# A change to a kernel

A Trainium2 kernel in Tile. Each change is traced through the code before it is run; then its result is given, and at the end why.

## The inputs

From the reference program:

~~~python
D_MODEL = 1024
BATCH = 1
SEQ = 256
DEPTH = 2
FOURIER_WIDTH = D_MODEL // 2
FOURIER_GROUPS = 4
CONV_WIDTH = D_MODEL // 2
CONV_KERNEL = 31
HEAD_DIM = 64
N_Q_HEADS = D_MODEL // HEAD_DIM
N_KV_HEADS = N_Q_HEADS // 4
WINDOW = 128
BLOCK = 128
ROPE_THETA = 10000.0
N_EXPERTS = 16
EXPERT_FF = D_MODEL
CAPACITY_FACTOR = 2
EPS = 1e-6
N_EVEN = (DEPTH + 1) // 2
N_ODD = DEPTH // 2
F32 = jnp.float32
DEPTH_2 = 1
GRID_W = 64
CTX_LEN = 256
N_MIX_GROUPS = 4
D_GROUP = D_MODEL // N_MIX_GROUPS
D_MIX = N_MIX_GROUPS * D_GROUP
A_HEADS = 4
A_QK = 32
A_V = D_GROUP // A_HEADS
Q_BLOCK = 128
ROPE_BASE = 10000.0
B_HEADS = 4
B_DIM = D_GROUP // B_HEADS
WIN_R = 8
WIN_C = 16
POOL_SIZES = (2, 4, 8, 16)
POOL_CH = D_GROUP // len(POOL_SIZES)
HY_CH = D_GROUP
HY_ORDER = 2
HY_SHORT = 3
HY_BANDS = 16
HY_EMB = 1 + 2 * HY_BANDS
HY_HIDDEN = 64
HY_SIN_FREQ = 1.0
HY_MIN_DECAY = math.log(1e-2) / 1.5
HY_MAX_DECAY = math.log(1e-2) / 0.3
N_EXPERT_GROUPS = 4
TOPK_GROUPS = 1
TOP_K = 2
def setup_inputs(seed=0):
    out = dict(first_inputs(seed))
    for name, value in second_inputs(seed + 1).items():
        if name != "x":
            out[name + "_2"] = value
    return out
def setup_inputs(seed=0):
    import zlib
    import numpy as np
    out = dict(_drawn_inputs(seed))
    spreads = {}
    factors = {'mix_norm_g': 8.0,
     'ffn_norm_g': 3.786,
     'conv_b': 3.47,
     'conv_ln_g': 8.0,
     'conv_ln_b': 8.0,
     'attn_sink': 8.0,
     'router_b': 8.0,
     'b_rpb_2': 34.04,
     'a_lambda_2': 3.678,
     'pool_scale_2': 2.865}
    for name, (base, spread) in spreads.items():
        noise = np.random.default_rng([zlib.crc32(name.encode()), seed]).standard_normal(out[name].shape)
        drawn = base * np.exp(spread * noise) if base else spread * noise
        out[name] = jnp.asarray(drawn.astype(out[name].dtype))
    for name, factor in factors.items():
        out[name] = (out[name] * factor).astype(out[name].dtype)
    return out
~~~

## The kernel

This version passes the check below. Parts that the changes do not touch are left out, as marked.

~~~python
import math
from contextlib import ExitStack, contextmanager
import numpy as np
import concourse.bass as bass
import concourse.tile as tile
from concourse import mybir
from concourse._compat import with_exitstack
F32 = mybir.dt.float32
BF16 = mybir.dt.bfloat16
I32 = mybir.dt.int32
U32 = mybir.dt.uint32
AF = mybir.ActivationFunctionType
# ... lines 13 to 15 left out
D = 1024
S = 256
E = 16
# ... lines 19 to 30 left out
        self.at, self.n, self.parts = {}, 0, []
# ... lines 32 to 36 left out
        self.at[name] = (self.n, w)
# ... lines 38 to 120 left out
def tap_pack(i):
# ... lines 122 to 129 left out
    p.add("ts", ks)
# ... lines 131 to 228 left out
        self.tiles = tiles
# ... lines 230 to 234 left out
        self.tiles, self.freed = {}, set()
# ... lines 236 to 259 left out
    live = [list(g) if isinstance(g, tuple) else [g, 1] for g in gens]
# ... lines 261 to 272 left out
def trunk_kernel(ctx: ExitStack, tc: tile.TileContext, I: dict, O: dict):
    nc = tc.nc
    V, A, G, T = nc.vector, nc.scalar, nc.gpsimd, nc.tensor
    keep = ctx.enter_context(tc.tile_pool(name="keep", bufs=1, reuse_waits="tile"))
    ring = ctx.enter_context(tc.tile_pool(name="ring", bufs=RING))
# ... lines 278 to 319 left out
    def by_cols(key, cs):
        for c in cs:
# ... lines 322 to 326 left out
    def experts(l, lo=0, hi=E):
# ... lines 328 to 362 left out
    for e in range(E):
# ... lines 364 to 472 left out
    def fill(n=1):
        while n and fillers:
# ... lines 475 to 478 left out
            except StopIteration:
                fillers.pop(0)
# ... lines 481 to 501 left out
        A.activation(spare, after, AF.Sqrt, scale=0.0)
# ... lines 503 to 560 left out
    def add_gated(acc, gb, b, h, pool, ss, tag, bufs=2):
# ... lines 562 to 637 left out
    def mixer0():
        L0 = l0_consts()
        with tc.tile_pool(name="m0", bufs=1, reuse_waits="tile") as wk, ExitStack() as inner:
# ... lines 641 to 652 left out
            for dst, nm, j in ((kc[:, 0], "tc", 0), (kc[:, 1], "tc", 1), (ks[:, 0], "ts", 0), (ks[:, 1], "ts", 1), (kb, "tb0", 0)):
# ... lines 654 to 696 left out
            wb = inner.enter_context(tc.tile_pool(name="m0b", bufs=1, reuse_waits="tile"))
            Y = [wb.tile([128, 512], F32, name=f"Y{f}") for f in range(4)]
            for j in range(2):
                re, im = U[j], U[2 + j]
                t = wb.tile([128, 512], F32, name="yt", bufs=2)
                V.tensor_tensor(Y[j], re, kc[:, j], op=OP.mult)
                V.tensor_tensor(t, im, ks[:, j], op=OP.mult)
                V.tensor_tensor(Y[j], Y[j], t, op=OP.subtract)
                t = wb.tile([128, 512], F32, name="yt", bufs=2)
                V.tensor_tensor(Y[2 + j], im, kb if j == 0 else kc[:, 1], op=OP.mult)
                V.tensor_tensor(t, re, ks[:, j], op=OP.mult)
                V.tensor_tensor(Y[2 + j], Y[2 + j], t, op=OP.add)
# ... lines 709 to 728 left out
            for b in range(2):
                p = bank()
                T.matmul(p, cv("ones", 0, 1), cb, start=True, stop=False)
                for f in (0, 2, 1, 3):
                    T.matmul(p, inv[:, f, b * 128:(b + 1) * 128], Y[f], start=False, stop=f == 3)
# ... lines 734 to 767 left out
            gb = gate_rows([wb.tile([128, 512], F32, name=f"Y{h}") for h in range(2)], gqs[0, 0])
# ... lines 769 to 812 left out
    def moe_ec(l, ss, side=None, last=None):
        shsc, gq = ada[l, 1], gqs[l, 1]
        with tc.tile_pool(name=f"moe{l}", bufs=1, reuse_waits="tile") as wk:
# ... lines 816 to 848 left out
            afs = [wk.tile([16, S], F32, name="hid", bufs=2) for _ in range(2)]
# ... lines 850 to 861 left out
            bd = wk.tile([128, D], F32, name="Y")[:16, :512].rearrange("p (a b) -> p a b", a=16)
# ... lines 863 to 891 left out
            for g in range(4):
                Y = wk.tile([128, D], F32, name="Y")
                gT = wk.tile([128, S], F32, name="gT")
                V.tensor_scalar(gT, cv("iota_r"), cc[:, 16 + g:17 + g], None, op0=OP.is_equal)
                for j in range(4):
# ... lines 897 to 901 left out
                    if e == E - 1:
                        table_of_roots(sg[0:1, 0:1])
                    pu = proj32(("up", l, e), lambda kt: xg[:, kt, 32 * j:32 * j + 32])
                    hid = wk.tile([128, 256], F32, name="hid", bufs=2)
                    V.tensor_tensor(hid, pu[:, :256], sg, op=OP.mult)
                    pt = bank()
                    for h in range(2):
                        T.transpose(pt[:, h * 128:(h + 1) * 128], hid[:, h * 128:(h + 1) * 128], ident)
# ... lines 910 to 912 left out
                    for q in range(4):
                        V.scalar_tensor_tensor(Y[32 * j:32 * j + 32, q * 256:(q + 1) * 256], pd[32 * q:32 * q + 32, :256],
# ... lines 915 to 923 left out
                for b in range(2):
                    for h in range(2):
                        p = bank()
                        T.matmul(p, gT[:, b * 128:(b + 1) * 128], Y[:, h * 512:(h + 1) * 512], start=True, stop=True)
# ... lines 928 to 939 left out
    def rope_setup():
# ... lines 941 to 948 left out
        cs = keep.tile([128, 2, 32], F32, name="rcos")
# ... lines 950 to 953 left out
        A.activation(cs, r, AF.Sin, scale=-1.0, bias=cv("halfpi"))
# ... lines 955 to 960 left out
        return sn, cs, maskb, idb, nsink
    def mixer1(ss, rope):
        sn, cs, maskb, idb, nsink = rope
        with tc.tile_pool(name="m1", bufs=1, reuse_waits="tile") as wk:
# ... lines 965 to 973 left out
            def rope_part(c, b, p, nh):
# ... lines 975 to 977 left out
                V.tensor_tensor(q[:, :nh].rearrange("p h u r -> p (h u) r"), p[:, :nh * 64].rearrange("p (h r) -> p h r", r=32),
                                cs[:, b][:, None, :].to_broadcast([128, 2 * nh, 32]), op=OP.mult)
# ... lines 980 to 1040 left out
            def values(k):
# ... lines 1042 to 1046 left out
                for u in range(2):
                    e = P.pop((k, u))
# ... lines 1049 to 1160 left out
    def mixer2(ss, ss2, spec, hcT, kT, va, bk, bv, lam):
        hkc, hks, hkb = spec["kc"], spec["ks"], spec["kb"]
        with tc.tile_pool(name="m2", bufs=1, reuse_waits="tile") as wk:
# ... lines 1164 to 1240 left out
            def attention_a():
# ... lines 1242 to 1266 left out
                for t in range(4):
                    softmax(scores(*steps[t]), *steps[t])
                    yield
                    attend(po, es.pop(steps[t]), va, *steps[t])
# ... lines 1271 to 1291 left out
            def attention_b():
# ... lines 1293 to 1316 left out
                for t in range(4):
# ... lines 1318 to 1320 left out
                    attend(po, es.pop(steps[t]), bv, *steps[t])
# ... lines 1322 to 1329 left out
            def short(g, j0):
                p = yield from g
                for j in range(2):
                    c = j0 + j
                    ws = vv("hsw")[:, 3 * c:3 * c + 3]
                    A.activation(hs[:, c], p[:, j], AF.Identity, bias=vv("hsb")[:, c:c + 1], scale=ws[:, 1:2])
                    V.scalar_tensor_tensor(hs[:, c, 1:], p[:, j, :255], ws[:, 0:1], hs[:, c, 1:], op0=OP.mult, op1=OP.add)
                    V.scalar_tensor_tensor(hs[:, c, :255], p[:, j, 1:], ws[:, 2:3], hs[:, c, :255], op0=OP.mult, op1=OP.add)
# ... lines 1338 to 1358 left out
            def hyena():
# ... lines 1360 to 1391 left out
                Y = yield from spectrum(tok[:, 0], 0)
# ... lines 1393 to 1395 left out
                for b in range(2):
                    for f in range(4):
                        T.matmul(p[:, b * 256:(b + 1) * 256], inv[:, f, b * 128:(b + 1) * 128], Y[f], start=f == 0, stop=f == 3)
                V.tensor_tensor(tok[:, 1], tok[:, 1], p.rearrange("p (b c) -> p b c", b=2), op=OP.mult)
                yield
                Y = yield from spectrum(tok[:, 1], 1)
                yield
                p = bank()
                for j in range(2):
                    for f in range(4):
                        T.matmul(p[:, j * 256:(j + 1) * 256], Y[f][:, j * 128:(j + 1) * 128], inv[:, f], start=f == 0, stop=f == 3)
# ... lines 1407 to 1437 left out
    def moe2(ss):
        shsc = ada[2, 1]
        with tc.tile_pool(name="moe2", bufs=1, reuse_waits="tile") as wk, ExitStack() as moe2_stack:
# ... lines 1441 to 1503 left out
            tail = []
            @contextmanager
            def in_turn():
                with ExitStack() as held:
                    if tail:
                        held.enter_context(tc.issue_after(tail[-1].ins))
                    yield
            def scatter(sT, Y, k):
                for b in range(2):
                    for h in range(2):
                        p = bank()
                        last = T.matmul(p, sT[:k, b * 128:(b + 1) * 128], Y[:k, h * 512:(h + 1) * 512], start=True, stop=True)
                        V.tensor_tensor(x[:, b, h * 512:(h + 1) * 512], x[:, b, h * 512:(h + 1) * 512], p, op=OP.add)
                return last
            def place(name, shape, t):
                n = t.get("own", "")
                return wk.tile(shape, F32, name=name + n, bufs=1 if n else 2)
            def take(cols_, t, w=64):
                m = w * len(cols_)
                oh = t["oh"] = place("oh", [128, 2, 128], {})
                xg = t["xg"] = place("xg", [128, 8, 128], {})
# ... lines 1525 to 1533 left out
                            last = T.matmul(p[:, j * 128:j * 128 + m], n[:, b, dt * 128:(dt + 1) * 128], oh[:, b, :m], start=b == 0, stop=b == 1)
                    for j in range(4):
                        dt = 4 * d4 + j
                        if j % 2:
                            A.activation(xg[:, dt, :m], p[:, j * 128:j * 128 + m], AF.Identity,
                                         bias=shsc[:, 0, dt:dt + 1], scale=shsc[:, 1, dt:dt + 1])
                        else:
                            V.tensor_scalar(xg[:, dt, :m], p[:, j * 128:j * 128 + m], shsc[:, 1, dt:dt + 1],
                                            shsc[:, 0, dt:dt + 1], op0=OP.mult, op1=OP.add)
                return last
            dram = moe2_stack.enter_context(tc.tile_pool(name="rows2", bufs=1, space=bass.MemoryType.DRAM))
            table = dram.tile([S + 1, D], F32, name="rows")
            G.dma_start(table[0:S].rearrange("(b p) d -> p b d", p=128), n)
            G.memset(fg[0:1], 0.0)
            G.dma_start(table[S:S + 1], fg[0:1])
            G.dma_start(fg, bass.AP(tensor=g_.tensor, offset=g_.offset, ap=[[0, 128], [1, D]]))
            names_ = small.tile([128, 2], F32, name="rown", bufs=1)
            V.tensor_scalar(names_, cv("iota_c"), -float(S), None, op0=OP.add)
            def ask(cols_, t, w=64):
                m = w * len(cols_)
                oh = place("oh", [128, 2, 128], {})
                it = cv("iota_r")[:, :w]
                for b in range(2):
                    for i, (sl, _) in enumerate(cols_):
                        V.tensor_scalar(oh[:, b, w * i:w * i + w], it, sl[:, b:b + 1], None, op0=OP.is_equal)
                p = bank()
                for b in range(2):
                    last = T.matmul(p[:m, 0:1], oh[:, b, :m], names_[:, b:b + 1], start=b == 0, stop=b == 1)
                at_f = small.tile([128, 1], F32, name="atf")
                at_i = small.tile([128, 1], I32, name="ati")
                V.tensor_scalar(at_f[:m], p[:m, 0:1], float(S), None, op0=OP.add)
                V.tensor_copy(at_i[:m], at_f[:m])
                t["rows"] = place("xt", [128, D], {})
                G.indirect_dma_start(t["rows"][:m], None, table, bass.IndirectOffsetOnAxis(at_i[:m, 0:1], 0))
                return last
            def receive(t):
                xg = t["xg"] = place("xg", [128, 8, 128], {})
                for d4 in range(2):
                    p = bank()
                    for j in range(4):
                        dt = 4 * d4 + j
                        last = T.transpose(p[:, j * 128:(j + 1) * 128], t["rows"][:, dt * 128:(dt + 1) * 128], ident)
                    for j in range(4):
                        dt = 4 * d4 + j
                        if j % 2:
                            A.activation(xg[:, dt], p[:, j * 128:(j + 1) * 128], AF.Identity,
                                         bias=shsc[:, 0, dt:dt + 1], scale=shsc[:, 1, dt:dt + 1])
                        else:
                            V.tensor_scalar(xg[:, dt], p[:, j * 128:(j + 1) * 128], shsc[:, 1, dt:dt + 1],
                                            shsc[:, 0, dt:dt + 1], op0=OP.mult, op1=OP.add)
                return last
            def way_back(cols_, t, w=64):
                m = w * len(cols_)
                og, sT = place("ohg", [128, 2, 128], {}), place("sT", [128, S], t)
                t["sT"] = sT
                it = cv("iota_r")[:, :w]
                for b in range(2):
                    for i, (sl, gt) in enumerate(cols_):
                        t["last"] = V.tensor_scalar(og[:, b, w * i:w * i + w], it, sl[:, b:b + 1], gt[:, b:b + 1],
                                            op0=OP.is_equal, op1=OP.mult)
                p = bank()
                for b in range(2):
                    last = T.transpose(p[:m, b * 128:(b + 1) * 128], og[:, b, :m], ident)
                A.copy(sT[:m], p[:m, :256])
                return last
            def mlp(e, t, i, get=None):
                c, xg, last = slice(64 * i, 64 * i + 64), t["xg"], None
                rows = [slice(64 * h, 64 * h + 64) for h in range(2)]
                weights = get or (lambda nm: [st.get(((nm, e), k)) for k in range(2)])
                def up(nm):
                    w = weights(nm)
                    p = bank("u", 3)
                    for kt in range(8):
                        for h in range(2):
                            last = T.matmul(p[rows[h], :256], xg[:, kt, c], w[kt // 4][:, kt % 4, h * 256:(h + 1) * 256], start=kt == 0, stop=kt == 7)
                    if get is None:
                        free((nm, e), 2)
                    return p, last
                pg, last = up("w1")
                sg = wk.tile([128, 256], F32, name="sg", bufs=2)
                A.activation(sg, pg[:, :256], AF.Silu)
                yield last
                pu, last = up("w3")
                hid = wk.tile([128, 256], F32, name="hid", bufs=2)
                V.tensor_tensor(hid, pu[:, :256], sg, op=OP.mult)
                yield last
                pt = bank()
                for j in range(2):
                    last = T.transpose(pt[:, j * 128:(j + 1) * 128], hid[:, j * 128:(j + 1) * 128], ident)
                hidT = wk.tile([128, 2, 128], F32, name="hidT", bufs=2)
                A.copy(hidT, pt[:, :256])
                if e is None:
                    table_of_roots(hidT[0:1, 0, 0:1])
                yield last
                w = weights("w2")
                pd = bank()
                for kt in range(4):
                    for h in range(2):
                        last = T.matmul(pd[rows[h]], hidT[:, kt % 2, rows[kt // 2]], w[kt // 2][:, kt % 2, h * 512:(h + 1) * 512], start=kt == 0, stop=kt == 3)
                if get is None:
                    free(("w2", e), 2)
                gq2 = gqs[2, 1]
                if "Y" not in t:
                    t["Y"] = place("Y", [128, D], t)
                for h in range(2):
                    V.tensor_tensor(t["Y"][c, h * 512:(h + 1) * 512], pd[rows[h]], gq2[rows[h]], op=OP.mult)
                yield last
            keys = wk.tile([128, 3, 16], F32, name="keys")
            top = small.tile([128, 8], F32, name="top")
            at = wk.tile([128, 8], F32, name="jobat")
            jk = wk.tile([128, 8], F32, name="jobk")
            je = wk.tile([128, 8], F32, name="jobe")
            ji = wk.tile([1, 16], I32, name="jobi")
            def job_slots(j):
                rs = small.tile([128, 2, 2], F32, name="jobrs")
                oe = small.tile([128, 16], F32, name="em")
                both_ = wk.tile([128, 2, 2, 16], F32, name="jobsel")
                V.tensor_scalar(oe, cv("iota_r")[:, :16], je[:, j:j + 1], None, op0=OP.is_equal)
                for k, src in enumerate((rank, gates)):
                    V.tensor_tensor(both_[:, k], src, oe[:, None, :].to_broadcast([128, 2, 16]), op=OP.mult)
                    V.tensor_reduce(rs[:, k], both_[:, k], axis=AX.X, op=OP.add)
                V.tensor_scalar(rs[:, 0], rs[:, 0], jk[:, j:j + 1], None, op0=OP.subtract)
                return [(rs[:, 0], rs[:, 1])]
            def job_weights(j):
                e = nc.values_load(ji[0:1, j:j + 1], engines=(mybir.EngineType.SP,), min_val=0, max_val=15,
                                   skip_runtime_bounds_check_because="held between 0 and 15 above")
                def load(nm):
                    t = ring.tile([128, 2 * SLOT], F32, name="w")
                    v = I[f"moe_{nm}_2"].rearrange("e p i k n -> p e (i k n)")
                    nc.sync.dma_start(t, v[:, bass.ds(e, 1)].rearrange("p e n -> p (e n)"))
                    return [w.rearrange("p (a b) -> p a b", a=2 if nm == "w2" else 4) for w in (t[:, :SLOT], t[:, SLOT:])]
# ... lines 1665 to 1671 stand in the diff
                run(mlp(None, t, 0, ws))
                scatter(t["sT"], t["Y"], 64)
            def jobs(j=1):
                if j == JOBS:
                    return
                with tc.If(n_jobs > j):
                    job(j)
                    jobs(j + 1)
            def both_of(e0):
                return [(rank[:, :, e], gates[:, :, e]) for e in (e0, e0 + 1)]
            banks.close()
            pair_ps.append(ctx.enter_context(tc.tile_pool(name="ps2", bufs=5, space=PSUM)))
            ts = {0: {}}
            take(both_of(0), ts[0])
            way_back(both_of(0), ts[0])
            queue_behind.append(ts[0]["last"])
            fill(99)
            for k in range(3):
                V.scalar_tensor_tensor(keys[:, k], cnt, 64.5 + 64 * k, cv("iota_r")[:, 256 - 48 + 16 * k:256 - 32 + 16 * k], op0=OP.is_gt, op1=OP.mult)
            V.max(top, keys.rearrange("p k e -> p (k e)"))
            V.tensor_scalar(at, top, 0.0, None, op0=OP.is_gt)
            V.tensor_reduce(jk[:, 0:1], at, axis=AX.X, op=OP.add)
            V.tensor_copy(ji[:, 8:9], jk[0:1, 0:1])
            V.tensor_scalar(je, top, 224.0, None, op0=OP.is_ge)
            V.scalar_tensor_tensor(jk, top, 240.0, je, op0=OP.is_ge, op1=OP.add)
            V.tensor_scalar(je, top, -208.0, None, op0=OP.add)
            V.scalar_tensor_tensor(je, jk, -16.0, je, op0=OP.mult, op1=OP.add)
            V.tensor_scalar(je, je, 0.0, 15.0, op0=OP.max, op1=OP.min)
            V.tensor_scalar(jk, jk, 64.0, 64.0, op0=OP.mult, op1=OP.add)
            V.tensor_copy(ji[:, 0:8], je[0:1])
            n_jobs = nc.values_load(ji[0:1, 8:9], engines=ENGINES + (mybir.EngineType.SP,), min_val=0, max_val=JOBS,
                                    skip_runtime_bounds_check_because="a count of keys")
            prev = iter(())
            def turn_of(f):
                with in_turn():
                    last = f()
                if last is not None:
                    tail.append(last)
            first_job = job_slots(0)
# ... lines 1711 to 1741 stand in the diff
                    sums(ssf, b, h, x)
                    (V if b else G).tensor_tensor(n[:, b, hs], x[:, b, hs], fg[:, hs], op=OP.mult)
            r = rstd(ssf)
            for b in range(2):
                for h in range(2):
                    hs = slice(h * 512, (h + 1) * 512)
                    if h:
                        A.activation(n[:, b, hs], n[:, b, hs], AF.Copy, scale=r[:, b:b + 1])
                    else:
                        V.tensor_scalar(n[:, b, hs], n[:, b, hs], r[:, b:b + 1], None, op0=OP.mult)
                    (nc.sync if h else A).dma_start(O["out"].rearrange("o (b p) d -> p (o b) d", p=128)[:, b, hs], n[:, b, hs])
    spec = dict(kc=keep.tile([128, 2, 512], F32, name="hkc"), ks=keep.tile([128, 2, 512], F32, name="hks"),
                kb=keep.tile([128, 512], F32, name="hkb"))
    a10 = ada_first(1, 0)
    ss = mixer0()
    fill_until(lambda: (0, 1) in ada)
    fl = []
    def filter_part(n):
        def f(wk):
            if not fl:
                fl.append(filters(spec))
            for _ in range(n):
                next(fl[0])
        return f
    ss = moe_ec(0, ss, {2: filter_part(1), 3: filter_part(1), 4: filter_part(2), 5: filter_part(1)})
    fillers.extend([part(a10, 4), ada_first(1, 1), ada_second(0)])
    rope = rope_setup()
    ss = mixer1(ss, rope)
    with tc.tile_pool(name="pre2", bufs=1, reuse_waits="tile") as pre:
        hcT = pre.tile([128, 8, S], F32, name="hcT")
        kT = pre.tile([128, 2, 512], F32, name="kT")
        va = pre.tile([128, 4, 256], F32, name="va")
        bk = pre.tile([128, 2, 512], F32, name="bk")
        bv = pre.tile([128, 4, 256], F32, name="bv")
        lam = pre.tile([128, 1], F32, name="lam")
        cx = {}
        def context_norm(wk):
            minus_lambda(lam)
            c = cx[0] = hcT.rearrange("p k s -> p (k s)").rearrange("p (b d) -> p b d", b=2)
            G.dma_start(c, I["ctx_2"].rearrange("o (b p) d -> p (o b) d", p=128))
            scale_rows(c, c, rstd(all_sums(c)))
        def context_turn(wk):
            modulate(hcT, turn(cx[0]), ada["ctx"])
        def context_a(wk):
            run(to(kT[:, :, :256], feat(hcT, "k", 0)))
            run(to(va[:, 0:2], toks(hcT, "k", 256)))
        def context_b(wk):
            run(to(bk[:, :, :256], feat(hcT, 2, 0)))
            run(to(bv[:, 0:2], toks(hcT, 2, 256)))
        ss2 = small.tile([128, 2, 2], F32, name="ss2")
        ss = moe_ec(1, ss, {2: context_norm, 3: context_turn, 13: context_a, 14: context_b}, ss2)
        fillers.append(ada_second(1))
        ss = mixer2(ss, ss2, spec, hcT, kT, va, bk, bv, lam)
    moe2(ss)
def host_arrays(i):
    a = {k: np.ascontiguousarray(i[k]) for k in _BIG}
    a.update(weight_slots(i))
    vp = vec_pack(i)
    a["vec"] = vp.array()
    a["cst"] = main_consts().array()
    a["pos"] = cols(i["positions"][0], 2)
    tp, fw = tap_pack(i), filter_pack(i)
    a["tpc"] = tp.array()
    a["flfw"] = np.stack([filter_consts().array(SLOT), fw.array(SLOT)], 1)[:, :, None]
    a["l0c"] = l0_consts().array()
    a["dft"] = dft_consts().array(SLOT)
    a["pool"] = pool_consts().array(SLOT)
    a["masks"] = window_masks()
    a["wbias"] = window_layout(i["b_rpb_2"][0])
    return a, {"vec_pack": vp, "tp_pack": tp, "fw_pack": fw}
_BIG = ["x", "ada_b", "final_norm_g", "ctx_2", "ada_b_2", "final_g_2"]
def kernel(**inputs):
    import concourse.bacc as _bacc
    from concourse.bass_utils import run_bass_kernel_spmd as _run
    nc = _bacc.Bacc("TRN2", target_bir_lowering=False, num_devices=1)
    arrays, packs = host_arrays({k: np.asarray(v) for k, v in inputs.items()})
    ins, sent = dict(packs), {}
    for name, a in arrays.items():
        sent[f"in_{name}_dram"] = a
        ins[name] = nc.dram_tensor(f"in_{name}_dram", a.shape, mybir.dt.from_np(a.dtype), kind="ExternalInput").ap()
# ... lines 1822 to 1826 left out
~~~

## The check

Each version is built for the chip and then run in the instruction-level simulator with its race detector on. The run must end, and the outputs must be finite and agree with the reference within bounds. A version can fail by a data race, a semaphore race, a deadlock, NaN or inf, wrong values, a read of memory that it has not written, or a refusal by the build. The simulator fills memory that was never written with NaN and refuses most reads of bytes that still belong to an earlier tile. Tile gives a tile its slot at its first write; tiles of one tag take their slots in the order in which the code first writes them, while other ready work may be reordered; a deadlock over slots is found when the kernel is built.

## Change 1, to the kernel above

~~~diff
--- before.py
+++ after.py
@@ -1665,7 +1665,7 @@
                 ws = {nm: load(nm) for nm in ("w1", "w3", "w2")}
                 return lambda nm: ws[nm]
             def job(j):
-                ws, t = job_weights(j), {}
+                ws, t = job_weights(j), dict(own="j")
                 cs = job_slots(j)
                 take(cs, t)
                 way_back(cs, t)
@@ -1711,31 +1711,32 @@
             for e in range(E + 1):
                 cur = mlp(e, ts[e // 2], e % 2) if e < E else mlp(None, ts[E // 2], 0, first_ws)
                 if e % 2 == 0 and e < E:
-                    t2 = ts[e // 2 + 1] = dict(own="" if e + 2 < E else "z")
+                    t2 = ts[e // 2 + 1] = {}
                     cs = both_of(e + 2) if e + 2 < E else first_job
                 for k, g in enumerate((cur, prev, cur, prev)):
                     turn_of(lambda: next(g, None))
                     if k == 0 and e % 2 == 0 and e + 2 < E:
                         turn_of(lambda: ask(cs, t2))
+                    if k == 0 and e % 2 == 1:
+                        if e > 1:
+                            t = ts.pop(e // 2 - 1)
+                            turn_of(lambda: scatter(t["sT"], t["Y"], 128))
+                        turn_of(lambda: way_back(cs, t2))
                     if k == 2 and e % 2 == 1 and e + 1 < E:
                         turn_of(lambda: receive(t2))
                 if e % 2 == 0 and e < E:
                     if e + 2 == E:
                         turn_of(lambda: take(cs, t2))
-                    if e:
-                        t = ts.pop(e // 2 - 1)
-                        turn_of(lambda: scatter(t["sT"], t["Y"], 128))
-                    turn_of(lambda: way_back(cs, t2))
                     if e + 2 == E:
                         first_ws = job_weights(0)
                 prev = cur
             turn_of(lambda: next(prev))
-            t = ts.pop(E // 2 - 1)
-            turn_of(lambda: scatter(t["sT"], t["Y"], 128))
             turn_of(lambda: next(prev))
             jobs()
-            t = ts.pop(E // 2)
-            scatter(t["sT"], t["Y"], 64)
+            tail.clear()
+            for k in (E // 2 - 1, E // 2):
+                t = ts.pop(k)
+                turn_of(lambda: scatter(t["sT"], t["Y"], 64 if k == E // 2 else 128))
             for b in range(2):
                 for h in range(2):
                     hs = slice(h * 512, (h + 1) * 512)
~~~

### Trace

1. The diff, hunk by hunk.
 - `job(j)`: `t` becomes `dict(own="j")`, so `place` gives tags `sTj` and `Yj` in `wk` with `bufs=1`, in place of `sT` and `Y` with `bufs=2`.
 - Loop head: `t2` loses `own="z"` on the last pair; ts[8] now uses tags `sT` and `Y`.
 - After the k == 0 turn, odd e: `scatter` of pair e//2-1 if e > 1, then `way_back(cs, t2)`. The same calls leave the end of even e.
 - Tail: the scatter of ts[7] moves from before `jobs()` to after it; `tail.clear()` is added; ts[7] and ts[8] are scattered through `turn_of` with k of 128 and 64.

2. Space. `place` adds the suffix only for `sT` and `Y`; every other call passes `{}`. The z pair took S * 4 = 1024 bytes and D * 4 = 4096 bytes per partition, one buffer each. The j pair takes the same 1024 and 4096. The growth is zero.

3. When is each Y finished? `mlp(e)` yields after w1 (iteration e, k=0), after w3 (k=2), after the transposes (iteration e+1, k=1) and after w2 with the Y write (iteration e+1, k=3). So ts[0]["Y"] gets rows 0:64 at e=1, k=3 and rows 64:128 at e=2, k=3. The first new scatter comes at e=3, k=0, with e//2-1 = 0. Both halves are written. Middle: e=9 pops pair 3, whose second half came from `mlp(7)` at e=8, k=3. Last: e=15 pops pair 6, from `mlp(13)` at e=14, k=3. No scatter comes before its Y.

4. Does each pair have its sT before its scatter? ts[0]["sT"] is written before the loop. ts[1] gets its own at e=1 (the `e > 1` test skips only the scatter), ts[2] at e=3, and ts[8] at e=15. Each scatter in the loop comes at least one odd iteration later: ts[1] at e=5, ts[6] at e=15 after its `way_back` at e=11. Written under the same key, `t["sT"] = sT`.

5. Slots of `sT`, bufs 2. Order of first writes: ts[0] slot 0, ts[1] slot 1 at e=1. At e=3 `scatter` of ts[0] stands before `way_back`, so the third tile takes slot 0 after the matmuls that read it. At e=15 ts[6] and ts[7] hold the slots; ts[6] is scattered first, then ts[8] takes its slot. Could the `A.copy(sT[:m], ...)` block something the scatter needs? The scatter matmuls are earlier in the TensorE chain and need only old sT and Y. The wait points backwards.

6. Slots of `Y`, bufs 2. ts[0] is first written at e=1 k=3, ts[1] at e=3 k=3, ts[2] at e=5 k=3. At e=5 k=0 ts[1] is scattered, and ts[0] went at e=3. Near the end, ts[7] is first written at e=15 k=3, with ts[6] scattered at k=0 of that iteration. ts[8] is first written by the second `next(prev)` after the loop. Only ts[7] then holds a slot, so two slots suffice.

7. What do `cs` and `t2` mean at odd e? They are set only at even e, and the odd iteration uses the values of e-1. At e=15 they are `first_job` and ts[8], with m = 64. The lambdas run at once inside `turn_of`, so late binding of `t`, `t2` or `g` cannot matter. `first_job` is a view of a `jobrs` tile held one iteration longer; `job_slots` is next called only in `job(1)`, after its last reader, so its slot is not reused meanwhile.

8. Dictionary lifetime. Pops in the loop: e=3,5,...,15 give keys 0 to 6. At e=16 `mlp(None, ts[8], ...)` finds its entry, since nothing popped it. Keys 7 and 8 remain for the closing loop. No key is popped twice.

9. Across `jobs()`. Four tiles are alive through the conditionals: sT and Y of ts[7] and ts[8]. If a job asked for tag `sT` or `Y`, both slots would be held by tiles whose readers come after the conditional, a cycle. The first hunk closes exactly this: `place("sT", [128, S], t)` and `place("Y", [128, D], t)` in `job` now see own="j". `take` uses `oh` and `xg`, and `way_back` uses `ohg`; all of these have finished readers by then.

10. `sTj` and `Yj` with one buffer and nested jobs. `job(1)` ends with `scatter(t["sT"], t["Y"], 64)` before `jobs(2)` opens its inner conditional. The reuse in `job(2)` waits on matmuls already issued. `jobsel`, at the pool's `bufs=1`, follows the same pattern of an earlier reader and a nested writer.

11. Partial rows. In a job m = 64: `A.copy(sT[:m], ...)` writes rows 0:64, `mlp(None, t, 0, ws)` writes `Y[0:64]`, and the scatter reads `[:64]`. For ts[8] the closing loop gives `64 if k == E // 2`, with E // 2 = 8, while ts[7] gets 128, filled by i = 0 and i = 1. Rows 64:128 of ts[8], now in a slot that held an older pair, are not read.

12. Queue order edges. `in_turn` hangs TensorE instructions behind `tail[-1].ins`. Would the first scatter after `jobs()` refer to an instruction before the conditional? `tail.clear()` empties the same list that the closure tests, so ts[7]'s scatter takes no such edge, and ts[8]'s hangs behind ts[7]'s last matmul in the same block. Inside the jobs no `turn_of` is called. In the loop both `scatter` and `way_back` return their last TensorE instruction, and `t` or `t2` data flows forward only.

13. PSUM. Each scatter bank is started and stopped by one matmul of 512 columns, read by one VectorE add. `way_back` fills 256 columns and ScalarE copies them out. The number of banks asked for does not grow at any point: the u banks of `mlp` are read by Silu or the multiply that was traced before the new calls. The body of `bank` is left out, but `scatter`, `way_back` and `mlp` each have an evacuation that does not depend on a later bank.

14. Values. x receives the same additions, with pair 7 now added after the jobs. Jobs read `n`, `rank` and `gates`, not x. `n` is overwritten only by the final `tensor_tensor(n[:, b, hs], x...)`, after both scatters. `sums(ssf, b, h, x)` follows them too. The change is rounding only.

15. Weighing. The riskiest new access is the pair of `sT` and `Y` slots held across `jobs()`. It is closed by `dict(own="j")`, with `tail.clear()` closing the order edge. Slot order, liveness, row counts and space all agree. The remaining doubt is the builder's handling of tiles held over the conditional, which the old ts[8] needed as well. The forecast is a pass.

Verdict before the run: it passes the check (chance of passing: 88 in 100).

### Result

The version passed the check.

## Why change 1 passed

A near version deadlocked:

~~~text
DeadlockException: Deadlock detected!
Tile w_8887 (needed by I-8883, BassTileConditionalBlock from kernel.py::1677) is waiting for a slot of tag 'w' (without tag= or offset=, a tile's tag is its name) of pool 'ring' (bufs=7); only 1 of that tag's slots is held (by w_8752), but this control-flow block can't start until as many are free as its body uses.
If the tiles on a line above must be live at the same time, raise bufs= for their tag or give some of them another tag.
  line 1825, in kernel: with tile.TileContext(nc) as tc:
~~~

From that version to this one:

~~~diff
--- before.py
+++ after.py
@@ -1615,5 +1615,5 @@
                 yield last
                 pu, last = up("w3")
-                hid = place("hid", [128, 256], t)
+                hid = wk.tile([128, 256], F32, name="hid", bufs=2)
                 V.tensor_tensor(hid, pu[:, :256], sg, op=OP.mult)
                 yield last
@@ -1731,12 +1731,11 @@
                         first_ws = job_weights(0)
                 prev = cur
+            turn_of(lambda: next(prev))
+            turn_of(lambda: next(prev))
             jobs()
             tail.clear()
-            turn_of(lambda: next(prev))
-            t = ts.pop(E // 2 - 1)
-            turn_of(lambda: scatter(t["sT"], t["Y"], 128))
-            turn_of(lambda: next(prev))
-            t = ts.pop(E // 2)
-            turn_of(lambda: scatter(t["sT"], t["Y"], 64))
+            for k in (E // 2 - 1, E // 2):
+                t = ts.pop(k)
+                turn_of(lambda: scatter(t["sT"], t["Y"], 64 if k == E // 2 else 128))
             for b in range(2):
                 for h in range(2):
~~~

The closest risk is the conditional opened by `jobs()`. The message states the rule: the block "can't start until as many are free as its body uses", counted per tag. `ring` has `bufs=7`, and each job loads three `w` tiles.

`first_ws` also holds three `w` tiles. At e=16, k=0 reads `w1` and k=2 reads `w3`. The transposes and `w2` remain for the two calls of `next(prev)`. The passing version runs both calls before `jobs()`, so no traced reader of `first_ws` is left behind the block.

The near version called `jobs()` first. The message reports one slot "held (by w_8752)", likely the `w2` tile of `first_ws`, the only one of the three still unread. The block waits for that slot, and the tile's reader stands after the block. Six of seven slots were free, so the body's need was likely all seven; `JOBS` is not printed.

The two scatters may stay behind the block because their `sT` and `Y` tiles are in tags that the job body no longer uses: `dict(own="j")` gives it `sTj` and `Yj`. No run shows that line removed. The near run bears only on the `w` tag.

On a chip. No chip run of this version is shown, and a pass in the simulator leaves that open.

The trace in hindsight. Steps 9 and 10 decided it for `sT`, `Y` and the nested jobs. Step 9 counted "Four tiles are alive through the conditionals" among `sT` and `Y` but never counted the ring's `w` tiles, the tag that failed in the near version.

Step 14 is false twice. "Jobs read `n`, `rank` and `gates`, not x": `scatter` inside `job` reads x and writes it back, adding p. "`n` is overwritten only by the final `tensor_tensor`": the later `A.activation` and `V.tensor_scalar` overwrite it too. Neither upsets the result: the jobs only add to x, so moving pair 7 behind them changes the order of additions, and the writes to `n` all follow the scatters.

Step 13 rested on the left-out body of `bank`. The pass settles step 15's doubt over tiles held across the conditional, in build and simulator.

To carry over. When work moves across a Tile conditional block, count for every tag the body uses, the weight ring included, the tiles whose last reader stands after the block: those that the body itself does not use hold slots that it may need free to start.
